# A change to a kernel

A Trainium2 kernel in raw Bass. Each change is traced through the code before it is run; then its result is given, and at the end why.

## The inputs

From the reference program:

~~~python
D_MODEL = 1024
BATCH = 1
SEQ = 1024
DEPTH = 1
DEC_BATCH = 1
DEC_SEQ = 32
PAST_LEN = 512
CHUNK = 64
N_META = 16
D_RG = 1024
N_RG_HEADS = 16
RG_HEAD_DIM = D_RG // N_RG_HEADS
RG_CONV = 4
RG_C = 8.0
D_CV = 1024
CV_CONV = 31
D_MIX = D_RG + D_CV
D_IN = 2 * D_RG + 3 * D_CV
EPS = 1e-6
kernel_name = 'hymba_rglru_conformer_stream_step'
_drawn_inputs = setup_inputs
def setup_inputs(seed: int = 0) -> dict:
    key = jax.random.key(seed)
    ks = jax.random.split(key, 24)
    f32 = jnp.float32
    nrm = lambda k, s, sc: jax.random.normal(k, s, f32) * sc
    u = jax.random.uniform(ks[12], (DEPTH, D_RG), f32, 0.9, 0.999)
    a0 = u ** (1.0 / RG_C)
    lam = jnp.log(a0) - jnp.log1p(-a0)
    return {
        'x_prompt': nrm(ks[0], (BATCH, SEQ, D_MODEL), 1.0),
        'x_sample': nrm(ks[1], (DEC_BATCH, DEC_SEQ, D_MODEL), 1.0),
        'state_rg_h': nrm(ks[2], (DEPTH, DEC_BATCH, D_RG), 0.5),
        'state_rg_conv': nrm(ks[3], (DEPTH, DEC_BATCH, RG_CONV - 1, D_RG), 1.0),
        'state_cv_conv': nrm(ks[4], (DEPTH, DEC_BATCH, CV_CONV - 1, D_CV), 0.5),
        'meta_tokens': nrm(ks[5], (N_META, D_MODEL), 1.0),
        'pre_norm_g': 1.0 + nrm(ks[6], (DEPTH, D_MODEL), 0.02),
        'w_in': nrm(ks[7], (DEPTH, D_MODEL, D_IN), D_MODEL ** -0.5),
        'rg_conv_w': nrm(ks[8], (DEPTH, RG_CONV, D_RG), RG_CONV ** -0.5),
        'rg_conv_b': nrm(ks[9], (DEPTH, D_RG), 0.02),
        'rg_wa': nrm(ks[10], (DEPTH, N_RG_HEADS, RG_HEAD_DIM, RG_HEAD_DIM), RG_HEAD_DIM ** -0.5),
        'rg_ba': nrm(ks[11], (DEPTH, D_RG), 0.02),
        'rg_wx': nrm(ks[13], (DEPTH, N_RG_HEADS, RG_HEAD_DIM, RG_HEAD_DIM), RG_HEAD_DIM ** -0.5),
        'rg_bx': nrm(ks[14], (DEPTH, D_RG), 0.02),
        'rg_lambda': lam,
        'cv_conv_w': nrm(ks[15], (DEPTH, CV_CONV, D_CV), CV_CONV ** -0.5),
        'cv_conv_b': nrm(ks[16], (DEPTH, D_CV), 0.02),
        'cv_ln_g': 1.0 + nrm(ks[17], (DEPTH, D_CV), 0.02),
        'cv_ln_b': nrm(ks[18], (DEPTH, D_CV), 0.02),
        'cv_w_pw2': nrm(ks[19], (DEPTH, D_CV, D_CV), D_CV ** -0.5),
        'cv_b_pw2': nrm(ks[20], (DEPTH, D_CV), 0.02),
        'w_out': nrm(ks[21], (DEPTH, D_MIX, D_MODEL), D_MIX ** -0.5),
        'post_norm_g': 1.0 + nrm(ks[22], (DEPTH, D_MODEL), 0.02),
    }
def setup_inputs(seed=0):
    import zlib
    import numpy as np
    out = dict(_drawn_inputs(seed))
    spreads = {}
    factors = {'rg_ba': 8.0,
     'rg_bx': 8.0,
     'cv_conv_b': 2.737,
     'cv_ln_g': 4.788,
     'cv_ln_b': 5.623,
     'cv_b_pw2': 3.459,
     'post_norm_g': 3.99}
    for name, (base, spread) in spreads.items():
        noise = np.random.default_rng([zlib.crc32(name.encode()), seed]).standard_normal(out[name].shape)
        drawn = base * np.exp(spread * noise) if base else spread * noise
        out[name] = __import__('jax').numpy.asarray(drawn.astype(out[name].dtype))
    for name, factor in factors.items():
        out[name] = (out[name] * factor).astype(out[name].dtype)
    return out
~~~

## The kernel

This version passes the check below. Parts that the changes do not touch are left out, as marked.

~~~python
from contextlib import ExitStack
import numpy as np
import concourse.bass as bass
from concourse import mybir
from concourse.alu_op_type import AluOpType as ALU
F32 = mybir.dt.float32
F32R = mybir.dt.float32r
ACT = mybir.ActivationFunctionType
P = 128
D = 1024
KT = D // P
META, SEQ, DEC = 16, 1024, 32
T = META + SEQ + DEC
TO = SEQ + DEC
EPS = 1e-6
XCH = [(0, 358), (358, 358), (716, 356)]
OCH = 352
assert sum(n for _, n in XCH) == T and 3 * OCH == TO
RW = 4
# ... lines 20 to 22 left out
R_CH = R_LEN // 3
# ... lines 24 to 26 left out
CW = 31
CPAD = CW - 1
V_SAMPLE_IN = CPAD + META + SEQ + CPAD
V_IN = V_SAMPLE_IN + DEC
C_LEN = SEQ + CPAD + DEC
C_SAMPLE = SEQ + CPAD
C_CH = C_LEN // 3
assert 3 * C_CH == C_LEN and META + C_LEN + CPAD == V_IN
P_CW, P_RW, P_RB, P_BA, P_BX, P_LAM, P_CB, P_LG, P_LB, P_B2, P_PG, P_H0, P_RS, P_CS = (
    0, 31, 35, 36, 37, 38, 39, 40, 41, 42, 43, 44, 45, 48)
PAR = P_CS + CPAD
Q_CW, Q_BA, Q_BX, Q_SP, Q_NSP = PAR, PAR + CW, PAR + CW + 1, PAR + CW + 2, PAR + CW + 3
PARQ = Q_NSP + 1
# ... lines 40 to 44 left out
ORDER = {s: i for i, s in enumerate(SECTIONS)}
# ... lines 46 to 55 stand in the diff
          w_in, rg_conv_w, rg_conv_b, rg_wa, rg_ba, rg_wx, rg_bx, rg_lambda, cv_conv_w, cv_conv_b,
# ... lines 57 to 59 left out
    def take(nbytes):
        at = top[0]
        top[0] = at + (nbytes + 31) // 32 * 32
        assert top[0] <= nc.sbuf_usable_end, (top[0], nc.sbuf_usable_end)
        return at
    def at(name, shape, dt, offset):
# ... lines 66 to 78 stand in the diff
    w_lo = new("w_lo", [2, KT, P], F32R)
    w2_at = take(2 * 4 * D)
    w2_hi = at("w2_hi", [KT, P], F32R, w2_at)
    w2_lo = at("w2_lo", [KT, P], F32R, w2_at + 4 * D)
    par = new("par", [KT, PARQ])
    ident = new("ident", [P])
    mean_w = new("mean_w", [P])
    eps_col = new("eps_col", [1])
    WHI = [w_hi[:, 0], w_hi[:, 1], w2_hi[:, :, :]]
    WLO = [w_lo[:, 0], w_lo[:, 1], w2_lo[:, :, :]]
# ... lines 89 to 100 left out
    g_bcast = put("g_bcast", [D])
# ... lines 102 to 124 left out
    tanh_g = put("tanh_g", [T])
    cv_in = put("cv_in", [2, V_IN])
    acc = put("acc", [C_LEN])
    csum = put("csum", [C_LEN])
# ... lines 129 to 140 stand in the diff
    put3, _ = phase(arena + 4 * KT * TO)
    o_t = put3("o_t", [KT, TO])
    ssq = put3("ssq", [TO])
    rs_o = put3("rs_o", [3, 9])
    x_res = at("x_res", [2, D], F32, wstage_at)
    y_out = at("y_out", [2, D], F32, w2_at)
    ps = nc.alloc_psum_tensor("ps", [P, 8, 512], F32)
# ... lines 148 to 150 left out
    with ctx:
        def sem(name):
            return ctx.enter_context(nc.semaphore(name))
        x_loaded = [sem(f"x_loaded{i}") for i in range(4)]
        g_loaded = sem("g_loaded")
# ... lines 156 to 164 left out
        x_lo = sem("x_lo")
        par_turned = sem("par_turned")
        par_ready = sem("par_ready")
        der = sem("der")
        der_exp = sem("der_exp")
        pads = sem("pads")
        w_loaded = [sem("w_loaded0"), sem("w_loaded1")]
# ... lines 172 to 177 stand in the diff
        one_added = sem("one_added")
# ... lines 179 to 183 left out
        gates_read = sem("gates_read")
# ... lines 185 to 213 left out
        mean_done = sem("mean_done")
# ... lines 215 to 220 stand in the diff
        ln_silu = sem("ln_silu")
        v_hi = sem("v_hi")
        v_lo = [sem("v_lo0"), sem("v_lo1")]
# ... lines 224 to 230 left out
        yh = sem("yh")
        yl = sem("yl")
# ... lines 233 to 255 left out
        NX = len(x_tiles)
# ... lines 257 to 268 left out
        def _(sp):
            def load_x(t):
                for row, src, r0, n in x_tiles[t]:
                    if t >= 4:
                        sp.wait_ge(x_normed, t - 3)
                    sp.dma_start(x_in[row:row + n, t % 4, :], src[r0:r0 + n, :]).then_inc(x_loaded[t % 4], 16)
            def load_w(slot, src):
                sp.dma_start(wstage[:, slot], src).then_inc(w_loaded[slot], 16)
            def w_in_cols(s, c):
# ... lines 278 to 287 stand in the diff
                load_x(t)
            sp.wait_ge(w_los, 1)
            load_w(0, w_in_cols("x", 0))
            sp.wait_ge(w_los, 2)
            load_w(1, w_in_cols("v", 1))
            sp.wait_ge(w_los, 3)
# ... lines 294 to 323 left out
            sp.wait_ge(w_los, N_IN)
# ... lines 325 to 329 left out
            sp.wait_ge(sgc_out, 16 * KT)
# ... lines 331 to 339 stand in the diff
                    sp.wait_ge(yc, p * 2 + h + 1)
# ... lines 341 to 347 stand in the diff
            sp.dma_start(yr_spill[KT - 1], y_rg[:, :]).then_inc(yr_out, 16)
            sp.wait_ge(yr_out, 16 * KT)
            sp.wait_ge(h_saved, 2 * KT)
            sp.dma_start(yr[:, :, :], yr_spill.rearrange("k p t -> p k t")).then_inc(yr_in, 16)
# ... lines 352 to 365 stand in the diff
            for n, (c0, rows) in enumerate(flat):
                dst, r0 = (y_prompt[0], c0) if c0 < SEQ else (y_sample[0], 0)
                sp.wait_ge(y_ready, n + 1)
                sp.dma_start(dst[r0:r0 + rows, :], y_out[0:rows, n % 2]).then_inc(y_stored[n % 2], 16)
# ... lines 370 to 376 left out
        def _(pool):
# ... lines 378 to 392 left out
            TT = pool.tensor_tensor
            def take_wait():
                pool.sem_inc(pool_steps, 1)
            def w_lo_part(slot, stage, n):
                pool.wait_ge(w_his, n)
                TT(WLO[slot], wstage[:, stage], WHI[slot], ALU.subtract).then_inc(w_los, 1)
# ... lines 399 to 419 left out
            def tile(c, b, fst, second):
# ... lines 421 to 430 left out
                if not fst:
# ... lines 432 to 434 left out
                    else:
                        pool.wait_ge(csummed, c - 1)
                        take_wait()
                        TT(csum[:, :].rearrange("p (a n) -> p a n", a=1), csum[:, :].rearrange("p (a n) -> p a n", a=1),
                           conv_out[:, bass.ds(c, 1), :], ALU.add).then_inc(csummed, 1)
            w_lo_part(0, 0, 1)
            w_lo_part(1, 1, 2)
            w_lo_part(2, 0, 3)
            pool.wait_ge(par_turned, 1)
            pool.memset(rg_in[:, 0:RPAD], 0.0).then_inc(pads, 1)
            pool.memset(rg_in[:, R_SAMPLE_IN + DEC:R_IN + 1], 0.0).then_inc(pads, 1)
# ... lines 446 to 453 stand in the diff
            tile(2, 0, False, False)
            with pool.Fori(1, KT // 2 - 1) as i:
                tile(i * 2 + 1, 1, False, False)
# ... lines 457 to 471 stand in the diff
            for dst, row, n in ((rg_h_p[0], O_HP, 1), (rg_h_s[0], O_HS, 1), (rg_c_p[0, 0], O_RP, RPAD),
                                (rg_c_s[0, 0], O_RS, RPAD), (cv_c_p[0, 0], O_CP, CPAD),
                                (cv_c_s[0, 0], O_CS, CPAD)):
                pool.dma_start(dst, state_rows[row:row + n, :]).then_inc(st_out, 16)
            pool.wait_ge(st_out, 16 * 6)
        @block.tensor
        def _(pe):
# ... lines 479 to 482 left out
            def chunk(s, j, bank=None):
                bank = (BANK[s] + j) % 8 if bank is None else bank
                c0, n = (META + j * OCH, OCH) if s in ("gr", "gc") else XCH[j]
                w = WSLOT[s]
                for k in range(KT):
                    mm = product(ps[:, bank, 0:n], WHI[w][:, k], WLO[w][:, k],
                                 act_hi[:, k, c0:c0 + n], act_lo[:, k, c0:c0 + n], k == 0, k == KT - 1)
                mm.then_inc(proj, 1)
# ... lines 491 to 500 stand in the diff
                for m, bank in enumerate(banks):
                    mm = product(ps[:, bank, 0:R_CH], gate_h[:, m], gate_l[:, m],
                                 rg_xh[:, j * R_CH:(j + 1) * R_CH], rg_xl[:, j * R_CH:(j + 1) * R_CH],
                                 True, True)
                    mm.then_inc(gates, 1)
            def tile(c, fst):
                d = c + 1
                pe.wait_ge(w_los, c * NS + 4)
                if fst:
# ... lines 510 to 517 stand in the diff
                    pe.wait_ge(v_copied, 3)
                else:
                    pe.wait_ge(gr_read, c)
                for j in range(3):
                    chunk("v", j)
# ... lines 523 to 539 left out
                chunk("gr", 2)
                pe.wait_ge(gates_read, 6 * c + 2)
                gate_chunk(1)
# ... lines 543 to 564 stand in the diff
            c = KT - 1
            pe.wait_ge(w_los, c * NS + 3)
            pe.wait_ge(gates_read, 6 * c)
            for j in range(3):
                chunk("x", j)
            pe.wait_ge(w_los, N_IN - 1)
# ... lines 571 to 575 left out
            for j in range(3):
                mm = pe.matmul(ps[:, 1 + j, 0:C_CH], mean_w[:, :], csum[:, j * C_CH:(j + 1) * C_CH],
                               start=True, stop=True)
            mm.then_inc(mean_done, 1)
            pe.wait_ge(w_los, N_IN)
# ... lines 581 to 591 stand in the diff
            pe.wait_ge(gr_read, c + 1)
            chunk("gr", 2, LAST_GR_BANK[2])
            pe.wait_ge(ln_rstd, 1)
            pe.wait_ge(rgxl, c + 1)
            pe.wait_ge(gwl, 2 * c + 2)
# ... lines 597 to 603 stand in the diff
                            pe.wait_ge(gates_read, 6 * KT - 4)
                    else:
# ... lines 606 to 615 stand in the diff
                        pe.wait_ge(gr_read, KT - 1 + 3)
                        pe.wait_ge(gates_read, 6 * KT - 4 + 2 * h)
# ... lines 618 to 621 left out
            pe.wait_ge(gates_read, 6 * KT)
# ... lines 623 to 625 left out
            for k in range(KT):
# ... lines 627 to 633 stand in the diff
                return product(ps[:, j, 0:n], WHI[h][:, k], WLO[h][:, k],
# ... lines 635 to 641 stand in the diff
                        mm = o_steps(h, k, j, h == 0 and k == 0, h == 1 and k == KT - 1)
                        if h == 1 and k == KT - 1:
                            mm.then_inc(oproj, 1)
                if h == 0:
# ... lines 646 to 652 stand in the diff
                        for k in range(KT):
                            mm = o_steps(h, k, j, h == 0 and k == 0, h == 1 and k == KT - 1)
                        if h == 1:
                            mm.then_inc(oproj, 1)
                    if h == 0:
                        mm.then_inc(half_done, 1)
            e = KT - 1
            def turn_out(j):
                pe.wait_ge(o_ssq, 3 * e + j + 1)
                for i, (c0, rows) in enumerate(out_tiles[j]):
                    mm = pe.matmul(ps[0:rows, 3, i:i + 1], ssq[:, c0:c0 + rows], mean_w[:, 0:1],
                                   start=(i == 0), stop=True, skip_group_check=True)
                mm.then_inc(ss_done, 1)
                for i, (c0, rows) in enumerate(out_tiles[j]):
# ... lines 667 to 669 left out
                    for k in range(KT):
# ... lines 671 to 677 stand in the diff
                    for k in range(KT):
                        mm = o_steps(h, k, j, h == 0 and k == 0, h == 1 and k == KT - 1)
                mm.then_inc(oproj, 1)
# ... lines 681 to 684 left out
        def _(act):
# ... lines 686 to 688 left out
            def w_hi_part(slot, stage):
                A(WHI[slot], wstage[:, stage], ACT.Copy).then_inc(w_his, 1)
            act.preload_act_table(ACT.Sqrt)
            act.wait_ge(consts, 6)
            def x_stats(t):
                rows = x_rows[t]
# ... lines 695 to 697 left out
                A(sq_junk[0:rows, :], x_in[0:rows, t % 4, :], ACT.Square,
                  accum_out=sums[0:rows, t:t + 1]).then_inc(x_ss, 1)
                act.wait_ge(x_ss, t + 1)
                A(sums[0:rows, t:t + 1], sums[0:rows, t:t + 1], ACT.Sqrt, scale=1.0 / D,
# ... lines 702 to 732 stand in the diff
                if not (isinstance(d, int) and d == 0):
                    act.wait_ge(glu_done, 2 * d)
                A(tanh_g[:, 0:716].rearrange("p (j n) -> p j n", j=2), ps[:, 4:6, 0:358], ACT.Tanh,
                  scale=0.5).then_inc(g_read, 1)
                act.wait_ge(proj, n + 3)
                A(tanh_g[:, 716:T], ps[:, 6, 0:356], ACT.Tanh, scale=0.5).then_inc(g_read, 1)
            def cv_setup(d, b, reuse):
                if reuse:
                    act.wait_ge(conv_done, d - 1)
                    act.wait_ge(cv_saved, 2 * d - 2)
                    take_wait()
                A(par_cv[:, b:b + 1, :], par[:, bass.ds(d, 1), :], ACT.Copy).then_inc(par_cv_set, 1)
                A(cv_in[:, b:b + 1, CPAD + META + SEQ:V_SAMPLE_IN],
                  par[:, bass.ds(d, 1), P_CS:P_CS + CPAD], ACT.Copy, scale=2.0).then_inc(cv_state_set, 1)
# ... lines 747 to 773 left out
            def rg_input(c, b, n, fst):
                act.wait_ge(proj, n + 2)
                A(rg_in[:, RPAD:RPAD + 716].rearrange("p (j n) -> p j n", j=2), ps[:, 6:8, 0:358],
                  ACT.Copy).then_inc(x_read, 1)
                act.wait_ge(proj, n + 3)
                A(rg_in[:, RPAD + 716:RPAD + META + SEQ], ps[:, 0, 0:324], ACT.Copy).then_inc(x_read, 1)
                A(rg_in[:, R_SAMPLE_IN:R_SAMPLE_IN + DEC], ps[:, 0, 324:356], ACT.Copy).then_inc(x_read, 1)
                act.wait_ge(st_read, c + 1)
                act.wait_ge(x_read, 3 * c + 3)
                if not fst:
                    act.wait_ge(ix_done, c)
                A(rg_x[:, :], rg_in[:, 0:R_LEN], ACT.Identity, scale=par_rg[:, b, P_RW:P_RW + 1],
                  bias=par_rg[:, b, P_RB:P_RB + 1]).then_inc(rtap0, 1)
            def rg_high(c):
                act.wait_ge(rtaps, 3 * c + 3)
                A(rg_xh[:, :], rg_x[:, :], ACT.Copy).then_inc(rgxh, 1)
            def silu_of_gc(c, n, fst):
                act.wait_ge(proj, n + 3)
                if not fst:
                    act.wait_ge(sgc_out, 16 * c)
                A(silu_gc[:, :].rearrange("p (j n) -> p j n", j=3), ps[:, 4:7, 0:OCH], ACT.Silu)\
                    .then_inc(gc_read, 1)
# ... lines 796 to 813 left out
            def tile(c, b, fst, last):
# ... lines 815 to 817 left out
                act.wait_ge(w_loaded[1], c * 32 + 48)
                w_hi_part(0, 1)
                cv_setup(c + 1, 1 - b, not fst)
                rg_setup(c, b, fst, not fst)
# ... lines 822 to 830 stand in the diff
                silu_of_gc(c, n + 9, fst)
                act.wait_ge(w_loaded[0], c * 48 + 96)
                w_hi_part(0, 0)
# ... lines 834 to 837 left out
                act.wait_ge(proj, n + 15)
                if not fst:
                    act.wait_ge(yr_out, 16 * c)
                act.wait_ge(w_loaded[1], c * 32 + 64)
                w_hi_part(1, 1)
                gates_chunk(c, b, 1)
                gates_chunk(c, b, 2, (5, 6))
# ... lines 845 to 854 stand in the diff
# ... lines 855 to 858 left out
# ... lines 859 to 868 stand in the diff
                act.wait_ge(proj, n + 7 + j)
                act.wait_ge(yr_out, 16 * c)
                A(y_rg[:, j * OCH:(j + 1) * OCH], ps[:, LAST_GR_BANK[j], 0:OCH], ACT.Silu)\
# ... lines 872 to 883 stand in the diff
            A(rstd_b[:, :], rstd_b[:, :], ACT.Exp, scale=-0.5).then_inc(ln_rstd, 1)
            act.preload_act_table(ACT.Silu)
# ... lines 886 to 906 stand in the diff
            def pw_weights(p):
                for h in range(2):
                    act.wait_ge(pw, p * 2 + h + 1)
                    act.wait_ge(w_loaded[h], p * 16 + 16 * ((3 if h == 0 else 2) * KT + 2))
                    w_hi_part(h, h)
# ... lines 912 to 920 left out
            for i in range(2):
                A(state_rows[0:NOUT, i * 512:(i + 1) * 512], ps[0:NOUT, 3 + 4 * i, :], ACT.Copy)\
                    .then_inc(st_rows, 1)
# ... lines 924 to 930 stand in the diff
            def o_chunk(e, j, fst, tokens=0):
                c0, n = YCH[j]
                act.wait_ge(oproj, e * 3 + j + 1)
                act.wait_ge(par_ready, 1)
                A(o_t[:, bass.ds(e, 1), c0:c0 + n], ps[:, j, 0:n], ACT.Copy,
                  scale=par[:, bass.ds(e, 1), P_PG:P_PG + 1].rearrange("p a n -> p (a n)"))\
# ... lines 937 to 958 left out
            for j in range(3):
                o_chunk(e, j, False, tokens=3 * j)
                act.wait_ge(ss_done, j + 1)
                for i, (c0, rows) in enumerate(out_tiles[j]):
                    A(rs_o[0:rows, 0, 3 * j + i:3 * j + i + 1], ps[0:rows, 3, i:i + 1], ACT.Sqrt,
                      bias=eps_col[0:rows, :]).then_inc(ss_root, 1)
        @block.vector
        def _(dve):
# ... lines 967 to 973 stand in the diff
                dve.reciprocal(sums[0:rows, t:t + 1], sums[0:rows, t:t + 1]).then_inc(x_rs, 1)
                dve.wait_ge(x_rs, t + 1)
                if t == 0:
                    dve.wait_ge(g_loaded, 16)
                if t >= 2:
                    dve.wait_ge(x_turned, t - 1)
                STT(out=x_norm[0:rows, t % 2, :], in0=x_in[0:rows, t % 4, :], scalar=sums[0:rows, t:t + 1],
# ... lines 981 to 996 stand in the diff
                ins.then_inc(der, 1)
                dve.wait_ge(der, step[0])
            dve.wait_ge(par_ready, 1)
            lam = par[:, :, P_LAM]
# ... lines 1001 to 1024 left out
            def tap(d, b, k):
                src, w = cv_in[:, b, META + k:META + k + C_LEN], par_cv[:, b, Q_CW + k:Q_CW + k + 1]
                if k > 0:
                    dve.wait_ge(taps, d * CPAD + k)
                if k == 0:
                    TS(acc[:, :], src, w, par_cv[:, b, P_CB:P_CB + 1], ALU.mult, ALU.add).then_inc(taps, 1)
                elif k < CPAD:
                    STT(out=acc[:, :], in0=src, scalar=w, in1=acc[:, :], op0=ALU.mult,
                        op1=ALU.add).then_inc(taps, 1)
                else:
                    STT(out=conv_out[:, bass.ds(d, 1), :].rearrange("p a n -> p (a n)"), in0=src, scalar=w,
                        in1=acc[:, :], op0=ALU.mult, op1=ALU.add).then_inc(conv_done, 1)
            def some_taps(d, b, first, end):
                for k in range(first, end):
                    tap(d, b, k)
# ... lines 1040 to 1057 left out
            def rtap(c, b, k):
                if k == 1:
                    dve.wait_ge(rtap0, c + 1)
                else:
                    dve.wait_ge(rtaps, 3 * c + k - 1)
                STT(out=rg_x[:, :], in0=rg_in[:, k:k + R_LEN], scalar=par_rg[:, b, P_RW + k:P_RW + k + 1],
                    in1=rg_x[:, :], op0=ALU.mult, op1=ALU.add).then_inc(rtaps, 1)
# ... lines 1065 to 1088 left out
            def q_part(c):
                dve.wait_ge(a2_done, c + 1)
                dve.wait_ge(ix_done, c + 1)
                STT(out=rc[:, :], in0=rc[:, :], scalar=1.0, in1=rb[:, :], op0=ALU.add,
                    op1=ALU.mult).then_inc(q_done, 1)
            def tile(c, b, fst, at):
                d, o = c + 1, 1 - b
                conv_start(d, o, False)
# ... lines 1097 to 1109 stand in the diff
                    if k == 26:
                        ix_part(c)
                    if k == 28:
# ... lines 1113 to 1119 stand in the diff
            with dve.Fori(1, KT // 2 - 1) as i:
# ... lines 1121 to 1134 left out
            dve.wait_ge(mean_done, 1)
# ... lines 1136 to 1161 stand in the diff
                    w_lo_part(h, h, p * 2 + N_PW + 3 + h)
# ... lines 1163 to 1168 left out
            with dve.Fori(1, KT // 2) as p:
# ... lines 1170 to 1176 stand in the diff
            def add_squares(e, j, fst):
                c0, n = YCH[j]
                dve.wait_ge(o_sq, e * 3 + j + 1)
                if fst:
                    dve.tensor_copy(ssq[:, c0:c0 + n], ps[:, 3, 0:n]).then_inc(o_ssq, 1)
# ... lines 1182 to 1232 left out
~~~

## The check

Each version is built for the chip and then run in the instruction-level simulator with its race detector on. The run must end, and the outputs must be finite and agree with the reference within bounds. A version can fail by a data race, a semaphore race, a deadlock, NaN or inf, wrong values, a read of memory that it has not written, or a refusal by the build. The simulator fills memory that was never written with NaN and refuses most reads of bytes that still belong to an earlier tile. The race detector takes semaphore waits and drains, with what follows from them, as order. Queue order serves between TensorE's matmuls and transposes, except in the row-tile case below; on another engine it does not order a compute instruction's write after an earlier compute instruction's read, whatever the distance. It also counts as data races, when nothing orders them, two engines on one PSUM bank and 32-partition quadrant, reads included; two matmuls from different row tiles of one tiling mode into one bank and quadrant; and two Pool instructions in which different Q7 cores both read or both write the same 16 partitions, the cores being counted from each operand's start partition. A wait on an engine's compute instruction covers its earlier compute instructions. Most reads of SBUF or PSUM bytes last written under another tensor's name are refused, padding included.

## Change 1, to the kernel above

~~~diff
--- before.py
+++ after.py
@@ -46,10 +46,14 @@
 WSLOT = {"g": 0, "v": 1, "x": 2, "gc": 0, "gr": 1}
 BANK = {"g": 4, "v": 0, "x": 6, "gc": 4, "gr": 1}
 GATE_R_BANK, GATE_I_BANK = 7, 0
+X_BANK = [0, 2, 6]
 LAST_GR_BANK = [7, 3, 7]
 N_IN = NS * KT
 N_PW = N_IN
 N_OUT = N_IN + KT
+SQ_TILES = [0, 1, 2, 3, 4, 6]
+LO_POOL = [1, 3, 6]
+LO_DVE = [0, 2, 4, 5, 7]
 DER_STEPS = 22
 YCH = [(0, 384), (384, 384), (768, 288)]
 def build(nc, x_prompt, x_sample, state_rg_h, state_rg_conv, state_cv_conv, meta_tokens, pre_norm_g,
@@ -66,13 +70,11 @@
         return nc.alloc_sbuf_tensor_at(name, [P] + shape, dt, offset=offset)
     def new(name, shape, dt=F32):
         return at(name, shape, dt, take(4 * int(np.prod(shape))))
-    act_hi_at = take(4 * KT * T)
-    act_hi = at("act_hi", [KT, T], F32R, act_hi_at)
-    y_cv = at("y_cv", [KT, T], F32, act_hi_at)
+    act_hi = new("act_hi", [KT, T], F32R)
     act_lo = new("act_lo", [KT, T], F32R)
     conv_at = take(4 * KT * C_LEN)
     conv_out = at("conv_out", [KT, C_LEN], F32, conv_at)
-    cv_hi = at("cv_hi", [KT, C_LEN], F32R, conv_at)
+    yc_lo = at("yc_lo", [KT, C_LEN], F32R, conv_at)
     wstage_at = take(2 * 4 * D)
     wstage = at("wstage", [2, KT, P], F32, wstage_at)
     w_hi = new("w_hi", [2, KT, P], F32R)
@@ -129,12 +131,11 @@
     assert 4 * D <= 4 * R_LEN
     par_rows = at("par_rows", [D], F32, arena)
     put2, spot2 = phase(cv_bufs)
-    sqs = put2("sqs", [2, C_LEN])
+    sqs = put2("sqs", [4, C_LEN])
+    rstd_at = spot2[0]
     rstd_b = put2("rstd_b", [C_LEN])
-    silu_v_at = spot2[0]
-    silu_v = put2("silu_v", [2, C_LEN])
     silu_l = at("silu_l", [2, TO], F32, cv_bufs)
-    state_rows = at("state_rows", [D], F32, silu_v_at)
+    state_rows = at("state_rows", [D], F32, rstd_at)
     assert arena + 4 * KT * TO <= cv_bufs
     yr = at("yr", [KT, TO], F32, arena)
     yr_lo = at("yr_lo", [KT, TO], F32R, arena)
@@ -172,6 +173,7 @@
         sp_steps = sem("sp_steps")
         w_his = sem("w_his")
         w_los = sem("w_los")
+        late_los = sem("late_los")
         proj = sem("proj")
         g_read = sem("g_read")
         v_copied = sem("v_copied")
@@ -215,6 +217,7 @@
         centred = sem("centred")
         squared = sem("squared")
         sq_used = sem("sq_used")
+        sq_paired = sem("sq_paired")
         var_done = sem("var_done")
         ln_rstd = sem("ln_rstd")
         z_done = sem("z_done")
@@ -278,10 +281,10 @@
                 return w_in_v[:, :, bass.ds(c * P + COLUMN[s] * D, P)]
             def after_reg_wait():
                 sp.sem_inc(sp_steps, 1)
-            for t in range(3):
+            load_x(0)
+            sp.dma_start(g_bcast[:, :], pre_norm_g.broadcast_to([P, D])).then_inc(g_loaded, 16)
+            for t in range(1, 4):
                 load_x(t)
-            sp.dma_start(g_bcast[:, :], pre_norm_g.broadcast_to([P, D])).then_inc(g_loaded, 16)
-            load_x(3)
             load_w(0, w_in_cols("g", 0))
             load_w(1, w_in_cols("v", 0))
             for t in range(4, NX):
@@ -331,9 +334,9 @@
             sp.wait_ge(ln_rstd, 1)
             for h in range(2):
                 sp.dma_start(silu_l[:, h], silu_spill[h]).then_inc(silu_loaded[h], 16)
-            sp.wait_ge(w_los, N_PW + 1)
+            sp.wait_ge(late_los, N_PW - N_IN + 1)
             load_w(0, w_pw_v[:, :, 2 * P:3 * P])
-            sp.wait_ge(w_los, N_PW + 2)
+            sp.wait_ge(late_los, N_PW - N_IN + 2)
             load_w(1, w_pw_v[:, :, 3 * P:4 * P])
             with sp.Fori(0, 2) as p:
                 for h in range(2):
@@ -341,7 +344,7 @@
                     after_reg_wait()
                     sp.dma_start(silu_l[:, h], silu_spill[bass.ds(p * 2 + h + 2, 1)])\
                         .then_inc(silu_loaded[h], 16)
-                    sp.wait_ge(w_los, p * 2 + N_PW + 3 + h)
+                    sp.wait_ge(late_los, p * 2 + N_PW - N_IN + 3 + h)
                     after_reg_wait()
                     load_w(h, w_pw_v[:, :, bass.ds(p * (2 * P) + (h + 4) * P, P)])
             sp.wait_ge(y_done, 2 * KT)
@@ -352,14 +355,14 @@
             for h in range(2):
                 sp.wait_ge(yc, 4 + h + 1)
                 sp.dma_start(silu_l[:, h], silu_spill[6 + h]).then_inc(silu_loaded[h], 16)
-                sp.wait_ge(w_los, N_PW + 7 + h)
+                sp.wait_ge(late_los, N_PW - N_IN + 7 + h)
                 load_w(h, w_out_v[:, (1 - h) * KT:(2 - h) * KT, 0:P])
             with sp.Fori(1, KT) as e:
                 for h in range(2):
-                    sp.wait_ge(w_los, N_OUT + 2 * e - 1 + h)
+                    sp.wait_ge(late_los, N_OUT - N_IN + 2 * e - 1 + h)
                     after_reg_wait()
                     load_w(h, w_out_v[:, (1 - h) * KT:(2 - h) * KT, bass.ds(e * P, P)])
-            sp.wait_ge(w_los, N_OUT + 2 * KT)
+            sp.wait_ge(late_los, N_OUT - N_IN + 2 * KT)
             flat = [t for j in out_tiles for t in j]
             for n, (c0, rows) in enumerate(flat[:2]):
                 sp.dma_start(x_res[0:rows, n], xp_v[c0:c0 + rows, :]).then_inc(xr_loaded[n], 16)
@@ -446,8 +449,8 @@
             pool.memset(cv_in[:, :, 0:CPAD], 0.0).then_inc(pads, 1)
             pool.wait_ge(pads, 3)
             add_one(0)
+            w_lo_part(0, 0, 4)
             conv_input(0, 0)
-            w_lo_part(0, 0, 4)
             w_lo_part(1, 1, 5)
             tile(0, 0, True, False)
             tile(1, 1, False, True)
@@ -457,15 +460,11 @@
                 tile(i * 2 + 2, 0, False, False)
             rg_low(KT - 1)
             y_part(KT - 2, KT - 1)
-            w_lo_part(0, 0, N_PW + 1)
-            pool.wait_ge(proj, 3 * N_IN)
-            for c in range(0, KT, 2):
-                if c == 4:
-                    w_lo_part(1, 1, N_PW + 2)
-                pool.wait_ge(v_hi, 2 * c + 2)
-                TT(act_lo[:, c, 0:SEQ], silu_v[:, c % 2, 0:SEQ], cv_hi[:, c, 0:SEQ],
+            for i, k in enumerate(LO_POOL):
+                pool.wait_ge(v_hi, 2 * k + 2)
+                TT(act_lo[:, k, 0:SEQ], conv_out[:, k, 0:SEQ], act_hi[:, k, 0:SEQ],
                    ALU.subtract).then_inc(v_lo[0], 1)
-                TT(act_lo[:, c, SEQ:TO], silu_v[:, c % 2, C_SAMPLE:C_LEN], cv_hi[:, c, SEQ:TO],
+                TT(act_lo[:, k, SEQ:TO], conv_out[:, k, C_SAMPLE:C_LEN], act_hi[:, k, SEQ:TO],
                    ALU.subtract).then_inc(v_lo[0], 1)
             y_part(KT - 1, KT - 1 + 3)
             pool.wait_ge(st_rows, 2)
@@ -491,10 +490,10 @@
             def turn_x(t):
                 rows = x_rows[t]
                 pe.wait_ge(x_normed, t + 1)
-                if t >= 2:
-                    pe.wait_ge(x_lo, t - 1)
+                if t >= 3:
+                    pe.wait_ge(x_lo, t - 2)
                 for k in range(KT):
-                    mm = pe.transpose(ps[:, 2 * (t % 2) + k // 4, k % 4 * P:k % 4 * P + rows],
+                    mm = pe.transpose(ps[:, X_BANK[t % 3] + k // 4, k % 4 * P:k % 4 * P + rows],
                                       x_norm[0:rows, t % 2, k * P:(k + 1) * P], ident[0:rows, 0:rows])
                 mm.then_inc(x_turned, 1)
             def gate_chunk(j, banks=(GATE_R_BANK, GATE_I_BANK)):
@@ -510,8 +509,9 @@
                     pe.wait_ge(g_read, 2)
                 else:
                     pe.wait_ge(gc_read, c)
-                    pe.wait_ge(gates_read, 6 * c)
                 for j in range(3):
+                    if j == 1 and not fst:
+                        pe.wait_ge(gates_read, 6 * c)
                     chunk("g", j)
                 pe.wait_ge(w_los, c * NS + 5)
                 if fst:
@@ -543,22 +543,21 @@
                 pe.wait_ge(gc_read, c + 1)
                 gate_chunk(2, (5, 6))
             pe.wait_ge(consts, 6)
-            for t in range(NX):
-                turn_x(t)
-                if t % 3 == 2:
-                    pe.wait_ge(w_los, 1)
-                    pe.wait_ge(x_lo, t + 1)
-                    chunk("g", t // 3)
+            for j, (t0, t1) in enumerate(((0, 5), (5, 8), (8, NX))):
+                for t in range(t0, t1):
+                    turn_x(t)
+                pe.wait_ge(w_los, 1)
+                pe.wait_ge(x_lo, 3 * j + 3)
+                chunk("g", j)
             pe.wait_ge(par_loaded, 16 * len(par_src))
-            pe.wait_ge(x_lo, NX)
             for k in range(KT):
-                mm = pe.transpose(ps[:, 2 + k // 4, k % 4 * P:k % 4 * P + PAR],
+                mm = pe.transpose(ps[:, 3 + 4 * (k // 4), k % 4 * P:k % 4 * P + PAR],
                                   par_rows[0:PAR, k * P:(k + 1) * P], ident[0:PAR, 0:PAR])
             mm.then_inc(par_turned, 1)
-            pe.wait_ge(par_ready, 1)
             pe.wait_ge(w_los, 2)
             for j in range(3):
                 chunk("v", j)
+            pe.wait_ge(par_ready, 1)
             tile(0, True)
             with pe.Fori(1, KT - 1) as c:
                 tile(c, False)
@@ -581,11 +580,14 @@
             pe.wait_ge(x_read, 3 * c + 3)
             chunk("gr", 0, LAST_GR_BANK[0])
             pe.wait_ge(gc_read, KT)
-            for k in range(KT):
-                pe.wait_ge(squared, k + 1)
+            for k in SQ_TILES:
+                if k < 4:
+                    pe.wait_ge(squared, k + 1)
+                else:
+                    pe.wait_ge(sq_paired, k // 2 - 1)
                 for j in range(3):
-                    mm = pe.matmul(ps[:, 4 + j, 0:C_CH], mean_w[:, :], sqs[:, k % 2, j * C_CH:(j + 1) * C_CH],
-                                   start=(k == 0), stop=(k == KT - 1))
+                    mm = pe.matmul(ps[:, 4 + j, 0:C_CH], mean_w[:, :], sqs[:, k % 4, j * C_CH:(j + 1) * C_CH],
+                                   start=(k == 0), stop=(k == SQ_TILES[-1]))
                 mm.then_inc(sq_used, 1)
             pe.wait_ge(centred, KT)
             chunk("gr", 1, LAST_GR_BANK[1])
@@ -597,7 +599,7 @@
             gate_chunk(0, (4, 5))
             def pw_pair(p, fst):
                 for h in range(2):
-                    pe.wait_ge(w_los, p * 2 + N_PW + h + 1)
+                    pe.wait_ge(late_los, p * 2 + N_PW - N_IN + h + 1)
                     if fst:
                         pe.wait_ge(centred, KT)
                         if h == 1:
@@ -606,10 +608,13 @@
                         pe.wait_ge(yc, p * 2 + h - 1)
                     for k in range(KT):
                         if fst:
-                            pe.wait_ge(v_lo[k % 2], k // 2 * 2 + 2)
+                            if k in LO_POOL:
+                                pe.wait_ge(v_lo[0], 2 * LO_POOL.index(k) + 2)
+                            else:
+                                pe.wait_ge(v_lo[1], 2 * LO_DVE.index(k) + 2)
                         for j in range(3):
                             mm = product(ps[:, 4 * h + j, 0:OCH], WHI[h][:, k], WLO[h][:, k],
-                                         cv_hi[:, k, j * OCH:(j + 1) * OCH],
+                                         act_hi[:, k, j * OCH:(j + 1) * OCH],
                                          act_lo[:, k, j * OCH:(j + 1) * OCH], k == 0, k == KT - 1)
                     mm.then_inc(pw, 1)
                     if fst:
@@ -627,7 +632,7 @@
                 mm = pe.transpose(ps[0:NOUT, 3 + 4 * (k // 4), k % 4 * P:(k % 4 + 1) * P],
                                   states[:, k, :], ident[:, :])
             mm.then_inc(st_turned, 1)
-            halves = [(cv_hi, act_hi), (act_lo, yr_lo)]
+            halves = [(act_hi, yc_lo), (act_lo, yr_lo)]
             def o_steps(h, k, j, start, stop):
                 hi, lo = halves[h]
                 c0, n = YCH[j]
@@ -635,7 +640,7 @@
                                hi[:, k, c0:c0 + n], lo[:, k, c0:c0 + n], start, stop)
             pe.wait_ge(yc, KT)
             for h in range(2):
-                pe.wait_ge(w_los, N_OUT + 1 + h)
+                pe.wait_ge(late_los, N_OUT - N_IN + 1 + h)
                 for k in range(KT):
                     pe.wait_ge(yl, h * KT + k + 1)
                     for j in range(3):
@@ -646,7 +651,7 @@
                     mm.then_inc(half_done, 1)
             with pe.Fori(1, KT - 1) as e:
                 for h in range(2):
-                    pe.wait_ge(w_los, e * 2 + N_OUT + 1 + h)
+                    pe.wait_ge(late_los, e * 2 + N_OUT - N_IN + 1 + h)
                     for j in range(3):
                         if h == 0:
                             pe.wait_ge(o_sq, e * 3 - 2 + j)
@@ -671,7 +676,7 @@
                         mm = pe.transpose(ps[0:rows, 4 + 2 * (n % 2) + k // 4, k % 4 * P:(k % 4 + 1) * P],
                                           o_t[:, k, c0:c0 + rows], ident[:, :])
                     mm.then_inc(o_turned, 1)
-            pe.wait_ge(w_los, N_OUT + 2 * KT)
+            pe.wait_ge(late_los, N_OUT - N_IN + 2 * KT)
             for j in range(3):
                 pe.wait_ge(o_sq, 3 * e - 2 + j)
                 for h in range(2):
@@ -702,31 +707,29 @@
                   bias=eps_col[0:rows, :]).then_inc(x_rt, 1)
             def x_hi_part(t):
                 rows = x_rows[t]
-                b = 2 * (t % 2)
+                b = X_BANK[t % 3]
                 act.wait_ge(x_turned, t + 1)
                 A(act_hi[:, :, t * P:t * P + rows].rearrange("p (b k) t -> p b k t", b=2),
                   ps[:, b:b + 2, :].rearrange("p b (k t) -> p b k t", t=P)[:, :, :, 0:rows],
                   ACT.Copy).then_inc(x_hi, 1)
-            for t in range(NX + 1):
+            for t in range(NX + 2):
                 if t < NX:
                     x_stats(t)
+                if t >= 2:
+                    x_hi_part(t - 2)
                 if t == 2:
                     act.wait_ge(w_loaded[0], 16)
                     w_hi_part(0, 0)
-                if t >= 1:
-                    x_hi_part(t - 1)
             act.wait_ge(w_loaded[1], 16)
             w_hi_part(1, 1)
             act.wait_ge(w_loaded[0], 32)
             w_hi_part(2, 0)
             act.wait_ge(par_turned, 1)
             A(par[:, :, 0:PAR].rearrange("p (b k) n -> p b k n", b=2),
-              ps[:, 2:4, :].rearrange("p b (k n) -> p b k n", n=P)[:, :, :, 0:PAR],
+              ps[:, 3:8:4, :].rearrange("p b (k n) -> p b k n", n=P)[:, :, :, 0:PAR],
               ACT.Copy).then_inc(par_ready, 1)
             act.wait_ge(der, 2)
             A(small[:, 1, :], small[:, 1, :], ACT.Exp, scale=-1.0).then_inc(der_exp, 1)
-            act.wait_ge(pads, 3)
-            act.wait_ge(der, DER_STEPS)
             def gate_tanh(d):
                 n = 0 if isinstance(d, int) and d == 0 else d * (3 * NS) - 9
                 act.wait_ge(proj, n + 2)
@@ -822,9 +825,9 @@
                 copy_v(c + 1, 1 - b)
                 act.wait_ge(w_loaded[0], c * 48 + 64)
                 w_hi_part(1, 0)
+                rg_input(c, b, n + 6, fst)
                 if not fst:
                     root(c - 1)
-                rg_input(c, b, n + 6, fst)
                 act.wait_ge(w_loaded[0], c * 48 + 80)
                 w_hi_part(2, 0)
                 rg_high(c)
@@ -845,10 +848,12 @@
                 A(y_rg[:, :].rearrange("p (j n) -> p j n", j=3), ps[:, 1:4, 0:OCH], ACT.Silu)\
                     .then_inc(gr_read, 1)
                 decay(c, b, fst)
-            cv_setup(0, 0, False)
             gate_tanh(0)
             act.wait_ge(w_loaded[0], 48)
             w_hi_part(0, 0)
+            act.wait_ge(pads, 3)
+            act.wait_ge(der, DER_STEPS)
+            cv_setup(0, 0, False)
             copy_v(0, 0)
             act.wait_ge(w_loaded[1], 32)
             w_hi_part(1, 1)
@@ -859,10 +864,11 @@
             c = KT - 1
             n = c * (3 * NS) + 6
             rg_setup(c, 1, False, True)
+            rg_input(c, 1, n, False)
+            silu_of_gc(c, n + 3, False)
+            rg_high(c)
             root(c - 1)
-            rg_input(c, 1, n, False)
-            rg_high(c)
-            silu_of_gc(c, n + 3, False)
+            act.preload_act_table(ACT.Silu)
             act.wait_ge(w_loaded[0], 16 * (3 * KT + 1))
             w_hi_part(0, 0)
             def last_silu(j):
@@ -872,12 +878,12 @@
                     .then_inc(gr_read, 1)
             for k in range(KT):
                 act.wait_ge(centred, k + 1)
-                if k >= 2:
-                    act.wait_ge(sq_used, k - 1)
-                A(sqs[:, k % 2, :], conv_out[:, k, :], ACT.Square).then_inc(squared, 1)
+                if k >= 4:
+                    act.wait_ge(sq_used, k - 3)
+                A(sqs[:, k % 4, :], conv_out[:, k, :], ACT.Square).then_inc(squared, 1)
                 if k == 1:
                     last_silu(0)
-            act.wait_ge(sq_used, KT)
+            act.wait_ge(sq_used, len(SQ_TILES))
             A(rstd_b[:, :].rearrange("p (j n) -> p j n", j=3), ps[:, 4:7, 0:C_CH], ACT.Ln,
               bias=eps_col[:, :]).then_inc(ln_rstd, 1)
             act.wait_ge(ln_rstd, 1)
@@ -886,21 +892,19 @@
             for k in range(KT + 1):
                 if k < KT:
                     act.wait_ge(z_done, k + 1)
-                    if k >= 2:
-                        act.wait_ge(v_lo[k % 2], k // 2 * 2)
-                    A(silu_v[:, k % 2, :], conv_out[:, k, :], ACT.Silu, scale=par[:, k, P_LG:P_LG + 1],
+                    A(conv_out[:, k, :], conv_out[:, k, :], ACT.Silu, scale=par[:, k, P_LG:P_LG + 1],
                       bias=par[:, k, P_LB:P_LB + 1]).then_inc(ln_silu, 1)
+                if k == 0:
+                    last_silu(1)
+                    last_silu(2)
+                    act.wait_ge(proj, 3 * N_IN)
                 if k >= 1:
                     act.wait_ge(ln_silu, k)
-                    A(cv_hi[:, k - 1, 0:SEQ], silu_v[:, (k - 1) % 2, 0:SEQ], ACT.Copy).then_inc(v_hi, 1)
-                    A(cv_hi[:, k - 1, SEQ:TO], silu_v[:, (k - 1) % 2, C_SAMPLE:C_LEN], ACT.Copy)\
+                    A(act_hi[:, k - 1, 0:SEQ], conv_out[:, k - 1, 0:SEQ], ACT.Copy).then_inc(v_hi, 1)
+                    A(act_hi[:, k - 1, SEQ:TO], conv_out[:, k - 1, C_SAMPLE:C_LEN], ACT.Copy)\
                         .then_inc(v_hi, 1)
-                if k == 2:
-                    last_silu(1)
-                if k == 4:
-                    last_silu(2)
-                    act.wait_ge(w_loaded[1], 16 * (2 * KT + 1))
-                    w_hi_part(1, 1)
+            act.wait_ge(w_loaded[1], 16 * (2 * KT + 1))
+            w_hi_part(1, 1)
             act.wait_ge(h_done, 2 * c)
             act.wait_ge(b_done, c)
             gates_chunk(c, 1, 0, (4, 5))
@@ -924,7 +928,7 @@
             act.wait_ge(pw, KT)
             for k in range(KT):
                 act.wait_ge(yc, k + 1)
-                A(cv_hi[:, k, 0:TO], y_cv[:, k, 0:TO], ACT.Copy).then_inc(yh, 1)
+                A(act_hi[:, k, 0:TO], conv_out[:, k, 0:TO], ACT.Copy).then_inc(yh, 1)
             act.wait_ge(yr_in, 16)
             for k in range(KT):
                 A(act_lo[:, k, 0:TO], yr[:, k, :], ACT.Copy).then_inc(yh, 1)
@@ -967,7 +971,7 @@
             STT, TT, TS = dve.scalar_tensor_tensor, dve.tensor_tensor, dve.tensor_scalar
             def w_lo_part(slot, stage, hi_count):
                 dve.wait_ge(w_his, hi_count)
-                TT(WLO[slot], wstage[:, stage], WHI[slot], ALU.subtract).then_inc(w_los, 1)
+                TT(WLO[slot], wstage[:, stage], WHI[slot], ALU.subtract).then_inc(late_los, 1)
             def x_norm_part(t):
                 rows = x_rows[t]
                 dve.wait_ge(x_rt, t + 1)
@@ -981,16 +985,16 @@
                     in1=g_bcast[0:rows, :], op0=ALU.mult, op1=ALU.mult).then_inc(x_normed, 1)
             def x_lo_part(t):
                 rows = x_rows[t]
-                b = 2 * (t % 2)
+                b = X_BANK[t % 3]
                 dve.wait_ge(x_hi, t + 1)
                 src = ps[:, b:b + 2, :].rearrange("p b (k t) -> p (b k) t", t=P)[:, :, 0:rows]
                 TT(act_lo[:, :, t * P:t * P + rows], src, act_hi[:, :, t * P:t * P + rows],
                    ALU.subtract).then_inc(x_lo, 1)
-            for t in range(NX + 1):
+            for t in range(NX + 2):
                 if t < NX:
                     x_norm_part(t)
-                if t >= 1:
-                    x_lo_part(t - 1)
+                if t >= 2:
+                    x_lo_part(t - 2)
             step = [0]
             def chain(ins):
                 step[0] += 1
@@ -1097,13 +1101,13 @@
                 gate_low(c)
                 tap(d, o, 3)
                 for k in range(4, CW):
-                    if not fst and k == 4:
+                    if not fst and k == at + 3:
                         b_part(c - 1)
-                    if not fst and k == 5:
+                    if not fst and k == at + 4:
                         scan(c - 1, 1 - b)
-                    if not fst and k == 6:
+                    if not fst and k == at + 5:
                         save_h(c - 1)
-                    if at <= k < at + 3:
+                    if not fst and at <= k < at + 3:
                         rtap(c, b, k - at + 1)
                     if k == at + 3:
                         save_rg(c)
@@ -1113,7 +1117,11 @@
                         q_part(c)
                     tap(d, o, k)
             conv_start(0, 0, True)
-            some_taps(0, 0, 3, CW)
+            some_taps(0, 0, 3, 26)
+            for k in range(1, RW):
+                rtap(0, 0, k)
+                tap(0, 0, 25 + k)
+            some_taps(0, 0, 29, CW)
             tile(0, 0, True, 4)
             tile(1, 1, False, 6)
             tile(2, 0, False, 7)
@@ -1136,26 +1144,29 @@
             for k in range(KT):
                 t = conv_out[:, k, :].rearrange("p (j n) -> p j n", j=3)
                 TT(t, t, ps[:, 1:4, 0:C_CH], ALU.subtract).then_inc(centred, 1)
+            for i, k in enumerate((4, 6)):
+                dve.wait_ge(squared, k + 2)
+                TT(sqs[:, k % 4, :], sqs[:, k % 4, :], sqs[:, k % 4 + 1, :], ALU.add).then_inc(sq_paired, 1)
+            w_lo_part(0, 0, N_PW + 1)
             dve.wait_ge(ln_rstd, 2)
             def ln_lo(k):
                 dve.wait_ge(v_hi, 2 * k + 2)
-                dve.wait_ge(proj, 3 * N_IN)
-                TT(act_lo[:, k, 0:SEQ], silu_v[:, k % 2, 0:SEQ], cv_hi[:, k, 0:SEQ],
+                TT(act_lo[:, k, 0:SEQ], conv_out[:, k, 0:SEQ], act_hi[:, k, 0:SEQ],
                    ALU.subtract).then_inc(v_lo[1], 1)
-                TT(act_lo[:, k, SEQ:TO], silu_v[:, k % 2, C_SAMPLE:C_LEN], cv_hi[:, k, SEQ:TO],
+                TT(act_lo[:, k, SEQ:TO], conv_out[:, k, C_SAMPLE:C_LEN], act_hi[:, k, SEQ:TO],
                    ALU.subtract).then_inc(v_lo[1], 1)
-            for k in range(KT + 2):
+            for k in range(KT + 3):
                 if k < KT:
-                    dve.wait_ge(squared, k + 1)
                     TT(conv_out[:, k, :], conv_out[:, k, :], rstd_b[:, :], ALU.mult).then_inc(z_done, 1)
-                if k >= 2 and k % 2:
-                    ln_lo(k - 2)
+                if k - 3 in LO_DVE:
+                    ln_lo(k - 3)
+            w_lo_part(1, 1, N_PW + 2)
             def pw_out(p):
                 for h in range(2):
                     k = p * 2 + h
                     dve.wait_ge(pw, k + 1)
                     dve.wait_ge(silu_loaded[h], p * 16 + 16)
-                    STT(out=y_cv[:, bass.ds(k, 1), 0:TO].rearrange("p a (j n) -> p (a j) n", j=3),
+                    STT(out=conv_out[:, bass.ds(k, 1), 0:TO].rearrange("p a (j n) -> p (a j) n", j=3),
                         in0=ps[:, 4 * h:4 * h + 3, 0:OCH], scalar=par[:, bass.ds(k, 1), P_B2:P_B2 + 1].rearrange("p a n -> p (a n)"),
                         in1=silu_l[:, h].rearrange("p (j n) -> p j n", j=3), op0=ALU.add,
                         op1=ALU.mult).then_inc(yc, 1)
@@ -1170,7 +1181,7 @@
                 pw_out(p)
             for k in range(KT):
                 dve.wait_ge(yh, k + 1)
-                TT(act_hi[:, k, 0:TO], y_cv[:, k, 0:TO], cv_hi[:, k, 0:TO], ALU.subtract).then_inc(yl, 1)
+                TT(yc_lo[:, k, 0:TO], conv_out[:, k, 0:TO], act_hi[:, k, 0:TO], ALU.subtract).then_inc(yl, 1)
             for k in range(KT):
                 dve.wait_ge(yh, KT + k + 1)
                 TT(yr_lo[:, k, :], yr[:, k, :], act_lo[:, k, 0:TO], ALU.subtract).then_inc(yl, 1)
~~~

### Trace

1. The hunks, in order.
- Constants: `X_BANK = [0, 2, 6]`, `SQ_TILES`, `LO_POOL`, `LO_DVE`.
- SBUF: `y_cv` and `cv_hi` go, and `yc_lo` aliases `conv_out`. `sqs` has 4 slots, `silu_v` goes, and `state_rows` sits at the address of `rstd_b`.
- Semaphores: `late_los` and `sq_paired` are new.
- SP: load order changes, and late weight waits use `late_los`.
- Pool: `w_lo_part(0, 0, 4)` moves before `conv_input`. The layer-norm low halves cover tiles 1, 3, 6.
- PE: transposes rotate over three bank pairs, "g" chunks are placed differently, parameters turn in banks 3 and 7, `gates_read` moves to j == 1, and the variance uses six products.
- ACT: two-tile lag for `x_hi_part`, `gate_tanh(0)` earlier, `root` after `rg_input`, SiLU in place, high halves into `act_hi`.
- DVE: two-tile lag, `late_los`, moved `b_part`/`scan`/`rtap`, paired squares, five low halves, `conv_out` as output.

2. Input rotation. T = 1072 gives nine tiles. Tile t uses banks 0-1, 2-3 or 6-7. `turn_x(3)` waits `x_lo >= 1`, and `turn_x(8)` waits `x_lo >= 6`, so tile t-3 has been read by both ACT and DVE (`x_lo_part` itself waits `x_hi`). `x_norm` keeps two slots, and DVE waits `x_turned, t - 1` before rewriting one. The lag is deadlock-free: in iteration 4 DVE norms tile 4, needing turn 2, then makes `x_lo` 3. PE turns 0 to 4 and only then waits for 3. After turn 7 it waits for 6, made in DVE iteration 7.

3. Could a "g" chunk hit a live transpose? Chunks 0 and 1 write banks 4 and 5, outside the rotation. Chunk 2 writes bank 6, used by tiles 2, 5 and 8, but `pe.wait_ge(x_lo, 3 * j + 3)` is 9 there. Columns 0:358 need tiles 0-2, 358:716 need tiles to 5, and the rest need all nine. The waits 3, 6, 9 match. `w_los >= 1` comes from Pool after ACT's conversion at t == 2, which needs nothing past the first turns.

4. Parameters go to `3 + 4 * (k // 4)`, banks 3 and 7, both free at `x_lo` 9. ACT reads `3:8:4`, the same two. The "v" chunks issued before `par_ready` write banks 0, 1, 2, so no bank is shared. The later x chunks, banks 6, 7, 0, come after `pe.wait_ge(par_ready, 1)`.

5. `gate_tanh(0)` now precedes `der` and `pads`. Does `tanh_g` overwrite live input buffers? ACT has waited `par_turned`, after all nine turns. Those turns imply the DVE norm reads of `x_in` and `g_bcast`; the par transposes themselves are complete. Pool reaches `w_lo_part(0, 0, 4)` after `add_one(0)`. ACT makes `w_his` 4 right after the tanh and asks `pads` 3 later, which Pool raised before `add_one`. No cycle.

6. PE tile: the first "g" chunk writes bank 4 before `gates_read, 6 * c`. The previous tile's gate chunks use 7/0 and 5/6, and bank 4 was read by the gc SiLU, covered by `gc_read, c`. Banks 5 and 6 still wait. This closes.

7. DVE schedule. The first convolution takes taps 3-25, then pairs `rtap` 1,2,3 with taps 26,27,28, then 29,30. All are covered once. `not fst` stops a second run in tile 0. `rtap(0,0,1)` needs `rg_input(0)`, whose printed waits are on `proj`, `st_read` and `x_read`. The source of `st_read` is left out. For later tiles `rtap(c)` now comes before `b_part(c-1)`, and ACT now runs `rg_input(c)` before `root(c-1)`. `rg_input` waits `ix_done, c`, made in the previous DVE tile, so there is no circular wait. `scan(c-1)` at `at + 4` is at most 11 for the printed values, before `ix_part` at 26.

8. Does `rg_input` overwrite `rg_in` too early? The rtaps are covered because ACT's `rg_high(c-1)` waited for all three. The wait for `save_rg(c-1)` would be in `rg_setup`, left out. In the last tile `silu_of_gc` now precedes `root`; its gc chunks follow `w_los, N_IN - 1`, with five PE lines left out. Nothing printed makes those chunks depend on `root`.

9. Weight counters. Pool makes 3 + 2 before the tiles, and ACT's tile shows five high parts, giving 5·8 = 40 = `N_IN`. DVE then increments `late_los`: 1 for slot 0, 2 for slot 1, then onward. PE's first pair waits 1 and 2, and SP waits 1 and 2 before reloading. Slot 0 is rewritten after `silu_of_gc` saw all gc products. Slot 1 is rewritten after `act.wait_ge(proj, 3 * N_IN)`. Each has one order.

10. Squares. ACT tile 4 waits `sq_used` 1, and tile 7 waits 4, so slots 0-3 are free. DVE sums slots 0+1 at `squared` 6 and 2+3 at `squared` 8. PE waits `sq_paired` 1 for tile 4 and 2 for tile 6, slots 0 and 2. Six products, start at 0, stop at 6, and ACT waits 6. Each square enters once. Sum preserved.

11. Overlays. Old phase 2 was 2+1+2 rows, the new is 4+1. `silu_l` takes 8448 bytes over the first two slots (8688). SP loads it after `ln_rstd`, behind `sq_used` 6 and hence behind the pair adds. Slots 2 and 3 may cover `acc` or `csum`, but ACT writes them behind `centred`, itself behind `mean_done`. `state_rows` needs 4096 of 4344 bytes, and its ACT write follows all eight `z_done` waits, so `rstd_b` has been read. Its ordering against the later `o_t`/`ssq` overlay depends on omitted lines.

12. Layer norm. At k == 0 ACT does `last_silu(1)` and `(2)`, then waits for all 120 chunks. PE can finish: `last_silu(0)` ran after square 1, allowing gr chunk 2 into bank 7. Only then is `act_hi` overwritten. Pool and DVE write `act_lo` after `v_hi`, which follows that same wait, so the removed direct `proj` waits are covered. DVE iteration k+3 handles low half k, and `range(KT + 3)` reaches 7. PE's targets are 2,4,6 on Pool and 2,4,6,8,10 on DVE, matching the lists. z no longer waits `squared`, but `ln_rstd` 2 follows every square on ACT.

13. Output in `conv_out`: `pw` k+1 follows every `v_lo`, hence all ACT, Pool and DVE reads of the old values. ACT copies to `act_hi` after `pw, KT`. DVE then writes `yc_lo` over identical addresses with equal pitch `C_LEN`, after `yh`, which ends ACT's read. PE reads only `yc_lo` columns 0:1056, all written under that name, after `yl`. The element at each address is read before its replacement in a same-address elementwise operation.

14. Forecast: no fault follows from the printed lines. The riskiest new access is the overwrite of `act_hi` by the SiLU high halves, closed by `act.wait_ge(proj, 3 * N_IN)`. The remaining risk is the earlier `rg_in` write and the moved `state_rows`, whose waits are not printed. A pass is expected.

Verdict before the run: it passes the check (chance of passing: 80 in 100).

### Result

The version passed the check.

## Why change 1 passed

A near version failed with a semaphore race:

~~~text
SemaphoreRace: DVE (I-4736) increments semaphore 124:w_los from 42 to 43 and is not ordered after SP (I-264)'s wait for it >= 42, which can be met by Pool (I-660) (incremented it to 42) and also by this update: on hardware the wait may pass after either.
~~~

From that version to this one (the hunks that bear on the fault; 8 others are left out):

~~~diff
--- before.py
+++ after.py
@@ -355,12 +356,12 @@
                 sp.wait_ge(yc, 4 + h + 1)
                 sp.dma_start(silu_l[:, h], silu_spill[6 + h]).then_inc(silu_loaded[h], 16)
-                sp.wait_ge(w_los, N_PW + 7 + h)
+                sp.wait_ge(late_los, N_PW - N_IN + 7 + h)
                 load_w(h, w_out_v[:, (1 - h) * KT:(2 - h) * KT, 0:P])
             with sp.Fori(1, KT) as e:
                 for h in range(2):
-                    sp.wait_ge(w_los, N_OUT + 2 * e - 1 + h)
+                    sp.wait_ge(late_los, N_OUT - N_IN + 2 * e - 1 + h)
                     after_reg_wait()
                     load_w(h, w_out_v[:, (1 - h) * KT:(2 - h) * KT, bass.ds(e * P, P)])
-            sp.wait_ge(w_los, N_OUT + 2 * KT)
+            sp.wait_ge(late_los, N_OUT - N_IN + 2 * KT)
             flat = [t for j in out_tiles for t in j]
             for n, (c0, rows) in enumerate(flat[:2]):
@@ -678,5 +677,5 @@
                                           o_t[:, k, c0:c0 + rows], ident[:, :])
                     mm.then_inc(o_turned, 1)
-            pe.wait_ge(w_los, N_OUT + 2 * KT)
+            pe.wait_ge(late_los, N_OUT - N_IN + 2 * KT)
             for j in range(3):
                 pe.wait_ge(o_sq, 3 * e - 2 + j)
@@ -973,5 +972,5 @@
             def w_lo_part(slot, stage, hi_count):
                 dve.wait_ge(w_his, hi_count)
-                TT(WLO[slot], wstage[:, stage], WHI[slot], ALU.subtract).then_inc(w_los, 1)
+                TT(WLO[slot], wstage[:, stage], WHI[slot], ALU.subtract).then_inc(late_los, 1)
             def x_norm_part(t):
                 rows = x_rows[t]
@@ -1149,4 +1148,5 @@
                 dve.wait_ge(squared, k + 2)
                 TT(sqs[:, k % 4, :], sqs[:, k % 4, :], sqs[:, k % 4 + 1, :], ALU.add).then_inc(sq_paired, 1)
+            w_lo_part(0, 0, N_PW + 1)
             dve.wait_ge(ln_rstd, 2)
             def ln_lo(k):
@@ -1161,4 +1161,5 @@
                 if k - 3 in LO_DVE:
                     ln_lo(k - 3)
+            w_lo_part(1, 1, N_PW + 2)
             def pw_out(p):
                 for h in range(2):
~~~

The easiest place to break was the hand-over of the low-half weight count from Pool to DVE. In this version DVE's `w_lo_part` ends in `.then_inc(late_los, 1)`, and Pool's ends in `.then_inc(w_los, 1)`. So `w_los` stops at `N_IN` = 40, all from Pool, and every later count is DVE's alone. The waits were rebased to match: SP's `sp.wait_ge(late_los, N_PW - N_IN + 2)` asks for 2, the value that DVE's `w_lo_part(1, 1, N_PW + 2)` produces.

The near version kept one semaphore. Pool made the parts for `N_PW + 1` and `N_PW + 2`, so it took `w_los` to 41 and 42, and DVE's next part took it to 43. SP's `sp.wait_ge(w_los, N_PW + 2)` waits for 42. The message says that this wait can be met by Pool (I-660) or by DVE (I-4736), since the DVE increment is not ordered after SP's wait, nor, as such a race requires, after Pool's increment to 42. Nothing printed makes DVE wait for SP to have passed it; DVE's `dve.wait_ge(w_his, hi_count)` orders it behind ACT, and through ACT's wait on `w_loaded[0]` behind SP's `load_w(0, w_pw_v[:, :, 2 * P:3 * P])`, which SP issues before its wait for 42. The deciding rule, one wait that increments of two engines can meet, comes from the message and the check.

A separate semaphore with a single incrementing engine removes that pair.

On a chip. No chip run of this version is shown, and a pass in the simulator leaves that open.

The trace in hindsight. The forecast was right. Step 9 decided it: Pool's 40 increments end `w_los`, DVE's begin `late_los` at 1, and the waits follow; it counted values without asking which engines could meet one wait. Step 7 is right that `rtap(c)` now comes before `b_part(c-1)`: the old code ran `b_part` at k == 4 and `rtap` from `at`, which is 6 and 7 in tiles 1 and 2. Its bound of 11 for `at + 4` is stated for the printed values only; the calls inside the DVE loop are left out. Steps 7, 8 and 11 rested on left-out lines: `st_read`, `rg_setup` and the order before the `o_t` overlay. The pass settles those doubts for the simulator only.

To carry over. When work that increments a counting semaphore moves to another engine, check for each wait whether increments of both engines could meet it; give the new engine its own semaphore and rebase every wait, or order its first increment behind the last old wait or behind the increments which that wait counts.
